# A change to a kernel

A Trainium2 kernel in raw Bass. Each change is traced through the code before it is run; then its result is given, and at the end why.

## The inputs

From the reference program:

~~~python
D_MODEL = 1024
BATCH = 1
SEQ = 256
DEPTH = 1
CHUNK = 64
GMLP_BLOCK = 128
GMLP_GROUPS = 4
GMLP_WIDTH = D_MODEL
GMLP_GROUP_DIM = GMLP_WIDTH // GMLP_GROUPS
SB_HEADS = 16
SB_HEAD_DIM = 64
SB_WIDTH = SB_HEADS * SB_HEAD_DIM
SB_QBLOCK = 128
D_FF = 2816
N_BRANCHES = 2
D_IN = 2 * GMLP_WIDTH + 3 * SB_WIDTH + N_BRANCHES * D_MODEL
EPS = 1e-6
DEPTH_2 = 2
N_MIXERS = 4
HEAD_DIM = 128
GLA_HEADS = 4
GLA_DK = D_MODEL // 2 // GLA_HEADS
GLA_DV = D_MODEL // GLA_HEADS
GLA_GATE_RANK = 16
GLA_GATE_NORMALIZER = 16.0
GLA_COLS = (GLA_HEADS * GLA_DK, GLA_HEADS * GLA_DK, GLA_HEADS * GLA_DV, GLA_HEADS * GLA_DV, GLA_GATE_RANK)
MOBA_HEADS = D_MODEL // HEAD_DIM
MOBA_BLOCK = 256
MOBA_TOPK = 3
MOBA_QCHUNK = 16
MOBA_COLS = (D_MODEL, D_MODEL, D_MODEL)
ROPE_THETA = 500000.0
ROPE_DIM = HEAD_DIM // 4
NEG_INF = -1e30
GDN_HEADS = D_MODEL // HEAD_DIM
GDN_DK = HEAD_DIM
GDN_WIDTH = GDN_HEADS * GDN_DK
GDN_CONV = 4
HGRN_HEADS = 8
HGRN_F_DIM = 128
def setup_inputs(seed=0):
    out = dict(first_inputs(seed))
    for name, value in second_inputs(seed + 1).items():
        if name != "x":
            out[name + "_2"] = value
    return out
def setup_inputs(seed=0):
    import zlib
    import numpy as np
    out = dict(_drawn_inputs(seed))
    spreads = {}
    factors = {'b_gate': 5.086,
     'gmlp_ln_g': 4.105,
     'gmlp_ln_b': 3.698,
     'ff2_norm': 2.933,
     'gla_b_gk_2': 8.0,
     'gla_norm_g_2': 8.0}
    for name, (base, spread) in spreads.items():
        noise = np.random.default_rng([zlib.crc32(name.encode()), seed]).standard_normal(out[name].shape)
        drawn = base * np.exp(spread * noise) if base else spread * noise
        out[name] = __import__('jax').numpy.asarray(drawn.astype(out[name].dtype))
    for name, factor in factors.items():
        out[name] = (out[name] * factor).astype(out[name].dtype)
    return out
~~~

## The kernel

This version passes the check below. Parts that the changes do not touch are left out, as marked.

~~~python
from contextlib import ExitStack
import numpy as np
import concourse.bass as bass
from concourse import mybir
F32 = mybir.dt.float32
FR = mybir.dt.float32r
I32 = mybir.dt.int32
ALU = mybir.AluOpType
ACT = mybir.ActivationFunctionType
AX = mybir.AxisListType.X
P = 128
D = 1024
FF = 2816
# ... lines 14 to 19 stand in the diff
CONSTS = 21
FIRST_EPS = 1e-6
LN_EPS = 1e-5
INV_FREQ = [float(v) for v in np.float32(500000.0) ** (-np.arange(0, 32, 2, dtype=np.float32) / np.float32(32))]
CBS = [(c0, min(512, FF - c0)) for c0 in range(0, FF, 512)]
def turn_pieces():
    rest, parts = 0.15915494309189533577, []
    for shift in (15, 28, 41, 54):
        part = np.floor(rest * 2.0 ** shift + 0.5) / 2.0 ** shift
        parts.append(float(part))
        rest -= part
    return parts
def advance(side):
    for g in list(side):
        if next(g, "end") == "end":
            side.remove(g)
def build(nc, x, ff1_norm, ff1_w_gate, ff1_w_up, ff1_w_down, mix_norm, w_in, b_gate, gmlp_ln_g, gmlp_ln_b,
          gmlp_w_s, gmlp_b_s, w_branch_a, w_branch_b, w_out, ff2_norm, ff2_w_gate, ff2_w_up, ff2_w_down,
          final_norm, positions, gla_w_in, gla_w_gk, gla_b_gk, gla_norm_g, gla_w_out, moba_w_in, moba_w_out,
          ffn_w_gu, ffn_w_down, ln_g, ln_b, out):
    ctx = ExitStack()
    with ctx:
        sems = {}
        def S(name):
            if name not in sems:
                sems[name] = ctx.enter_context(nc.semaphore("s_" + name))
            return sems[name]
# ... lines 47 to 49 left out
        raw = sb("raw", [P, NR, 1024])
        wh = sb("wh", [P, NS, 1024], FR)
        wl = sb("wl", [P, NS, 1024], FR)
        X = sb("X", [P, 2, D])
        XTH = sb("XTH", [P, 8, 256], FR)
        XTL = sb("XTL", [P, 8, 256], FR)
# ... lines 56 to 67 left out
        ps = ctx.enter_context(nc.psum_tensor("ps", [P, 8, 512], F32))
# ... lines 69 to 73 left out
        pos_i = st[:, 48:50].bitcast(I32)
# ... lines 75 to 77 left out
        gcol = st[:, 72:80]
# ... lines 79 to 116 left out
        with ExitStack() as phase:
# ... lines 118 to 122 left out
            OTH, OTL = [sb(n, [P, 8, 256], FR, phase) for n in ("OTH", "OTL")]
# ... lines 124 to 127 left out
        chunks, blocks = [], {}
        def block(name, w, c0, width, kts):
            per = min(kts, 1024 // width)
            at = len(chunks)
            for k0 in range(0, kts, per):
                n = min(per, kts - k0)
                src = w[k0 * P:(k0 + n) * P, c0:c0 + width].rearrange("(k p) n -> p k n", p=P)
# ... lines 135 to 171 left out
        for name, (b, at, end, width, kts) in blocks.items():
# ... lines 173 to 214 left out
        for half in range(2):
# ... lines 216 to 224 left out
        for half in range(2):
# ... lines 226 to 230 left out
        for key in (("la", 0), ("la", 1), "dec"):
# ... lines 232 to 258 left out
        def filled(key):
            return S("filled"), aux_table[key][1]
        def emptied(key):
            sem, count = aux_table[key][3]
            return S(sem), count
        def high(key):
            return S(f"hi{aux_table[key][0]}"), aux_table[key][4]
        def aux4(key):
            return ps[:, aux_bank(key), :].rearrange("p (k n) -> p k n", k=4)
        def rows(t):
            return slice(t * P, (t + 1) * P)
        def cols(half):
            return slice(512 * half, 512 * half + 512)
        def hsl(half):
            return slice(4 * half, 4 * half + 4)
        SCALED = (1, 2, 3)
        def load_chunk(e, j):
            src, n, width, k0 = chunks[j]
            if j >= NR:
                e.wait_ge(S("wl"), j - NR + 1)
# ... lines 279 to 290 stand in the diff
                    e.wait_ge(S(f"xg{t}{h}"), 7)
                    e.dma_start(out[0, rows(t), cols(h)], X[:, t, cols(h)]).then_inc(S("stored"), 16)
            e.wait_ge(S("stored"), 64)
        pe_seen = {"fills": 0}
        def pe_last_fill(key, ins):
            pe_seen["fills"] += 1
            assert aux_table[key][1] == pe_seen["fills"], key
            ins.then_inc(S("filled"), 1)
# ... lines 299 to 301 left out
        def pe_turn(e, key, srcs):
            pe_wait_free(e, key)
            for i, src in enumerate(srcs):
                ins = e.transpose(ps[:, aux_bank(key), i * P:(i + 1) * P], src, ident[:, :])
            pe_last_fill(key, ins)
        def pe_turn_x(e, stage, t, half):
            key = ("x", stage, t, half)
            if stage == 1:
                e.wait_ge(S("x1" if t else f"x0{half}"), 16)
            else:
                e.wait_ge(S(f"xg{t}{half}"), stage - 1)
            if stage in SCALED[1:]:
                pe_turn(e, key, [SC[:, 2 * t + half, rows(i)] for i in range(4)])
            else:
                pe_turn(e, key, [X[:, t, half * 512 + i * P:half * 512 + (i + 1) * P] for i in range(4)])
        def wait_parts(key_of):
            def wait(e, part, t, kt):
                if kt % 4 == 0:
                    if part == "h":
                        e.wait_ge(*high(key_of(t, kt // 4)))
                    else:
# ... lines 323 to 343 stand in the diff
                kt, w = k0 + c, slice(c * width, (c + 1) * width)
                if wait:
                    wait(e, "l", t, kt)
                ins = e.matmul(o, ll[:, kt, rows(t)], wh[:, s, w], start=False, stop=kt == kts - 1)
            if t == 1:
                ins.then_inc(S("used"), 1)
            elif j == end - 1:
                ins.then_inc(S("mm0"), 1)
        def pe_gemm(e, name, lh, ll, wait=None, tail=0):
            b, at, end, width, kts = blocks[name]
            tail = min(tail, end - at)
            for j in range(at, end - tail):
                for t in range(2):
                    yield t, j - at
                    pe_products(e, name, t, j, lh, ll, wait)
                yield None
            if tail:
                for t in range(2):
                    for j in range(end - tail, end):
                        yield t, j - at
                        pe_products(e, name, t, j, lh, ll, wait)
                yield None
        def pe_plain(e, name, lh, ll, wait=None, tail=0, side=()):
            for now in pe_gemm(e, name, lh, ll, wait, tail):
                if now is None:
# ... lines 369 to 376 stand in the diff
        def pe_last(e, name, lh, ll, stage, wait=None, tail=4):
            b, at, end, width, kts = blocks[name]
            for now in pe_gemm(e, name, lh, ll, wait, tail):
                if now == (1, end - at - 1) and stage in FIRST:
                    for t, h in FIRST[stage]:
                        pe_turn_x(e, stage, t, h)
                yield now
        def pe_ffn(e, f, stage, halves):
            HH, HL, SG, HB = ffn_tiles[f]
            def turn_h(cb, n):
                for t in range(2):
                    e.wait_ge(*ev(f"{f}u{512 * cb}", t))
                    pe_turn(e, ("h", f, cb, t), [HB[:, (2 * cb + t) % 4, rows(k)] for k in range(n // P)])
            wait_h = wait_parts(lambda t, cb: ("h", f, cb, t))
            before = None
            for cb, (c0, n) in enumerate(CBS):
                if cb == 0:
                    pe_first(e, f"{f}g0", stage, halves)
                else:
                    for i, now in enumerate(pe_gemm(e, f"{f}g{c0}", XTH, XTL)):
                        if now == (0, 1):
                            turn_h(*before)
                pe_plain(e, f"{f}u{c0}", XTH, XTL)
                before = (cb, n)
            for now in pe_gemm(e, f"{f}d0", HH, HL, wait_h):
                if now == (0, 1):
                    turn_h(*before)
            for now in pe_last(e, f"{f}d1", HH, HL, stage + 1, None, 5):
                if now == (0, 1) and f == "f1":
                    for t, h in EARLY:
                        pe_turn_x(e, 2, t, h)
        def pe_mixer(e):
            done = set()
            e.wait_ge(S("const"), CONSTS)
            def run(name, lh=XTH, ll=XTL, wait=None, tail=0, side=()):
# ... lines 412 to 417 left out
            def mix(half):
                for t in range(2):
                    key = ("mix", t, half)
                    pe_wait_free(e, key)
                    e.wait_ge(*emptied("ws"))
# ... lines 423 to 428 left out
            def turn_ya(half):
                for t in range(2):
                    e.wait_ge(*emptied(("mix", t, half)))
# ... lines 432 to 443 left out
            def attention():
# ... lines 445 to 450 left out
                def sums(k):
                    first, second = ps[:, 6, :].rearrange("p (a n) -> p a n", a=2), ps[:, 7, 256:512]
# ... lines 453 to 467 left out
                def scores(k):
                    key, m = ("z", k), k % 2
                    pe_wait_free(e, key)
                    e.wait_ge(*emptied(("qk", k)))
# ... lines 472 to 519 left out
            def wait_yb(e, part, t, kt):
                if t == 0:
                    e.wait_ge(S("yh" if part == "h" else "yl"), kt + 1)
# ... lines 523 to 527 left out
            for now in pe_gemm(e, "wb0", YBH, YBL, wait_yb):
# ... lines 529 to 538 left out
            for now in pe_gemm(e, "wo0", YAH, YAL, wait_parts(lambda t, half: ("m", t, half)), 4):
# ... lines 540 to 545 left out
        def pe_gla(e):
# ... lines 547 to 549 left out
            b, at, end, width, kts = blocks["low"]
            o, s = ps[0:16, bank_of("low", 0), 0:256], at % NS
            e.wait_ge(S(f"ev{bank_of('low', 0)}"), ev_count["low", 0] - 1)
            e.wait_ge(S("wl"), at + 1)
# ... lines 554 to 564 left out
            def gates():
# ... lines 566 to 598 left out
                def head_scores(h):
                    key = ("st", h)
                    pe_wait_free(e, key)
                    if h == 0:
                        for t in range(2):
                            e.wait_ge(*emptied(("qdt", t)))
                            e.wait_ge(*emptied(("kit", t)))
# ... lines 606 to 625 left out
                def head_out(h):
# ... lines 627 to 630 left out
                    e.wait_ge(*emptied(("kv", h)))
# ... lines 632 to 658 left out
            for now in pe_gemm(e, "go0", GTH, GTL, wait_parts(lambda t, half: ("o", t, half)), 4):
# ... lines 660 to 663 left out
        def pe_moba(e):
            done, pt, ot = set(), set(), set()
            def heads():
# ... lines 667 to 672 left out
                for i in range(8 + 1):
                    if i < 8:
                        m, key = i % 2, ("mz", i)
                        pe_wait_free(e, key)
                        e.wait_ge(*emptied(("mqk", i)))
# ... lines 678 to 694 left out
            def values():
                for h0 in range(0, 8, 2):
# ... lines 697 to 704 left out
                    for h in range(h0, h0 + 2):
                        e.wait_ge(*emptied(("mpt", h)))
# ... lines 707 to 713 left out
            def wait_ot(e, part, t, kt):
                if kt % 2 == 0 and t == 0:
                    e.wait_ge(S("vh" if part == "h" else "vl"), kt // 2 + 1)
            side = []
            pe_first(e, "mq0", 6, LAST[6])
            pe_plain(e, "mk0", XTH, XTL)
            done.add("mk0")
            side.append(heads())
            for name in ("mq1", "mk1", "mv0", "mv1"):
                pe_plain(e, name, XTH, XTL, side=side)
# ... lines 724 to 726 left out
            for now in pe_gemm(e, "mo0", OTH, OTL, wait_ot):
                if now is None:
                    advance(side)
                else:
                    while not {2 * now[1], 2 * now[1] + 1} <= ot:
                        advance(side)
            for now in pe_last(e, "mo1", OTH, OTL, 7):
                if now is None:
# ... lines 735 to 737 left out
        def pe_program(e):
            def idle(n):
                for _ in range(n):
                    e.matmul(ps[:, 6, 0:P], ident[:, :], ident[:, :], start=True, stop=True)
            e.wait_ge(S("const"), 2)
# ... lines 743 to 750 stand in the diff
            pe_gla(e)
            pe_ffn(e, "f3", 5, LAST[5])
            pe_moba(e)
            pe_ffn(e, "f4", 7, LAST[7])
        def act_program(e):
            at_chunk = {"next": 0, "step": 0, "own": 0, "rows": 0, "squares": None}
            def own(ins):
                at_chunk["own"] += 1
                ins.then_inc(S("act"), 1)
                return at_chunk["own"]
            def high_to(last):
                while at_chunk["next"] <= min(last, len(chunks) - 1):
                    j = at_chunk["next"]
                    m = chunks[j][1] * chunks[j][2]
                    if j >= NS:
                        e.wait_ge(S("used"), j - NS + 1)
                    e.wait_ge(S(f"raw{j % NR}"), 16 * (j // NR + 1))
                    e.activation(wh[:, j % NS, 0:m], raw[:, j % NR, 0:m], ACT.Copy).then_inc(S("wh"), 1)
                    at_chunk["next"] += 1
            def more():
                high_to(at_chunk["step"] + LEAD)
            def block(name, tail=0):
                b, at, end, width, kts = blocks[name]
                tail = min(tail, end - at)
                for j in range(at, end - tail):
                    high_to(j - 1 + LEAD)
                    at_chunk["step"] = j
# ... lines 778 to 781 left out
                if tail:
                    high_to(end - tail - 1 + LEAD)
                    yield 0
                    for j in range(end - tail, end - 2):
                        high_to(j + LEAD)
                    at_chunk["step"] = end - 1
                    yield 1
                    yield None
            def no_readout(name, tail=0, side=()):
                for t in block(name, tail):
                    if t is None:
                        advance(side)
# ... lines 794 to 807 stand in the diff
                e.wait_ge(*updated)
                if at_chunk["squares"] is not None:
                    e.wait_ge(*at_chunk["squares"])
                at_chunk["rows"] += half
                ins = e.activation(SQ, X[:, t, cols(half)], ACT.Square, accum_out=ss[:, 2 * t + half:2 * t + half + 1])
                if half == 0:
                    at_chunk["squares"] = (S("act"), own(ins))
                else:
                    ins.then_inc(S("sq"), 1)
                    at_chunk["squares"] = (S("sq"), at_chunk["rows"])
            def tables(name):
                e.preload_act_table_set(name)
            def first_x(stage):
                for r, h in FIRST.get(stage, ()):
                    split_x(stage, r, h)
            def ffn(f, stage, halves, rs_stage, side):
                HH, HL, SG, HB = ffn_tiles[f]
                left = list(halves)
                def split_h(cb, n):
                    for t in range(2):
                        key = ("h", f, cb, t)
                        m = n // P
                        split(key, HH[:, 4 * cb:4 * cb + m, rows(t)], aux4(key)[:, 0:m, :])
                before = None
                for cb, (c0, n) in enumerate(CBS):
                    name = f"{f}g{c0}"
                    steps = 0
                    for t in block(name, 4 if cb == 0 else 0):
# ... lines 836 to 841 left out
                        if cb == 0 and t == 0:
                            while left:
                                split_x(stage, *left.pop(0))
# ... lines 845 to 853 left out
                        e.activation(SG[:, t, 0:n], ps[:, bank_of(name, t), 0:n], ACT.Silu,
                                     scale=rs[:, t:t + 1] if rs_stage else 1.0).then_inc(ev(name, t)[0], 1)
# ... lines 856 to 879 left out
            def rotary():
                ang, a2, a1, a0, al, acc, pr, rd = [a[:, :, :] for a in rot]
                e.wait_ge(S("turns"), 1)
                e.activation(a1, pr, ACT.Sin, scale=6.2831854820251465).then_inc(S("sin"), 1)
                e.wait_ge(S("turns"), 2)
                e.activation(a0, a2, ACT.Sin, scale=6.2831854820251465).then_inc(S("cos"), 1)
# ... lines 886 to 889 left out
            def mixer():
                done = set()
                def plain(name, dst, half, side):
                    for t in block(name):
                        if t is None:
                            advance(side)
                        elif t == 0:
                            e.wait_ge(*product(name, t))
                            e.activation(dst[:, t, cols(half)], ps[:, bank_of(name, t), :], ACT.Copy,
                                         scale=rs[:, t:t + 1]).then_inc(ev(name, t)[0], 1)
                    done.add(name)
                def gelu(name, dst, half, t):
                    e.wait_ge(*product(name, t))
                    e.activation(dst[:, t, cols(half)], ps[:, bank_of(name, t), :], ACT.Gelu,
                                 scale=rs[:, t:t + 1]).then_inc(ev(name, t)[0], 1)
# ... lines 905 to 920 left out
                for t in block("u0"):
                    if t is not None:
                        if t == 0:
                            e.wait_ge(*emptied("ws"))
# ... lines 925 to 934 left out
                for t in block("q0"):
# ... lines 936 to 939 left out
                    elif t == 0:
                        e.wait_ge(*product("q0", 0))
                        e.activation(Q[:, 0, cols(0)], ps[:, bank_of("q0", 0), :], ACT.Copy,
                                     scale=rs[:, 0:1]).then_inc(ev("q0", 0)[0], 1)
# ... lines 944 to 946 left out
                def attention():
                    def copy_pair(k):
                        if k >= 2:
                            e.wait_ge(*filled(("z", k - 2)))
                        e.wait_ge(*filled(("qk", k)))
                        e.activation(QK[:, k % 2, :], ps[:, aux_bank(("qk", k)), :], ACT.Copy).then_inc(
# ... lines 953 to 955 left out
                    for k in range(8 + 1):
# ... lines 957 to 973 left out
                        if k < 8:
                            if k > 0:
                                e.wait_ge(S("spl"), k)
                            e.wait_ge(*emptied(("z", k)))
# ... lines 978 to 989 left out
                        if k < 8:
# ... lines 991 to 993 left out
                            e.activation(SPH[:, :], SP_, ACT.Copy).then_inc(S("sph"), 1)
                        more()
                        yield
                        if k > 0:
                            e.wait_ge(S("y"), k)
                            e.activation(YBH[:, k - 1, :], ps[:, 7, 0:256], ACT.Copy).then_inc(S("yh"), 1)
# ... lines 1000 to 1013 left out
                b, at, end, width, kts = blocks["wb0"]
# ... lines 1015 to 1038 left out
            def gla():
                done = set()
                def copy_first(name, dst, at):
                    e.wait_ge(*product(name, 0))
                    e.activation(dst[:, 0, at], ps[:, bank_of(name, 0), :], ACT.Copy).then_inc(ev(name, 0)[0], 1)
# ... lines 1044 to 1054 left out
                def gates():
                    yield
                    for t in range(2):
                        e.wait_ge(*emptied(("la", t)))
# ... lines 1059 to 1065 left out
                    e.wait_ge(*filled("dec"))
                    e.activation(DEC[:, :, :, :].rearrange("p t h c -> p (t h c)"), ps[:, aux_bank("dec"), 0:16],
                                 ACT.Exp).then_inc(emptied("dec")[0], 1)
# ... lines 1069 to 1071 left out
                    for t in range(2):
# ... lines 1073 to 1077 left out
                        e.wait_ge(*filled(("cum", t)))
                        e.activation(E1[:, 0, :], ps[:, b, :], ACT.Exp).then_inc(S("ecum"), 1)
                        e.activation(E1[:, 1, :], ps[:, b, :], ACT.Exp, scale=-1.0).then_inc(
                            emptied(("cum", t))[0], 1)
                        e.wait_ge(*filled(("suf", t)))
                        e.activation(KE[:, t, :], ps[:, b2, :], ACT.Exp).then_inc(emptied(("suf", t))[0], 1)
                        yield
                        for tag, dst in (("qdt", QDT), ("kit", KIT)):
                            e.wait_ge(*filled((tag, t)))
                            e.activation(dst[:, :, rows(t)], aux4((tag, t)), ACT.Copy).then_inc(
                                emptied((tag, t))[0], 1)
                        yield
                    def head_scores(h):
# ... lines 1091 to 1093 left out
                        e.wait_ge(*filled(("kv", h)))
                        e.activation(SS[:, m, 0, :], ps[:, aux_bank(("kv", h)), 0:256], ACT.Copy).then_inc(
# ... lines 1096 to 1127 left out
                for half in range(2):
                    name = f"gg{half}"
                    for t in block(name):
                        if t is None:
                            advance(side)
                        else:
                            e.wait_ge(*product(name, t))
                            e.activation(GG[:, t, cols(half)], ps[:, bank_of(name, t), :], ACT.Silu).then_inc(
# ... lines 1136 to 1145 left out
            def moba():
                done, pt, ot = set(), set(), set()
                parts = (slice(0, P), slice(P, 384))
                def copy_first(name, dst, half):
                    e.wait_ge(*product(name, 0))
                    e.activation(dst[:, 0, cols(half)], ps[:, bank_of(name, 0), :], ACT.Copy).then_inc(
                        ev(name, 0)[0], 1)
                def heads():
                    def copy_head(i):
                        if i >= 2:
                            e.wait_ge(*filled(("mz", i - 2)))
                        e.wait_ge(*filled(("mqk", i)))
                        e.activation(QKT[:, i % 2, :], ps[:, aux_bank(("mqk", i)), :], ACT.Copy).then_inc(
# ... lines 1159 to 1161 left out
                    for i in range(8 + 1):
# ... lines 1163 to 1168 left out
                        if i > 0:
                            key = ("mpt", i - 1)
                            e.wait_ge(*filled(key))
                            e.activation(PT[:, i - 1, :], ps[:, aux_bank(key), 0:384], ACT.Copy).then_inc(
# ... lines 1173 to 1183 left out
                def values():
                    for h0 in range(0, 8, 2):
# ... lines 1186 to 1188 left out
                        e.activation(OTH[:, h0:h0 + 2, :].rearrange("p a n -> p (a n)"), ps[:, 6 + h0 // 2 % 2, :],
                                     ACT.Copy).then_inc(S("vh"), 1)
# ... lines 1191 to 1193 left out
                for t in block("mq0", 4):
                    if t == 0:
                        for r, h in LAST[6]:
                            split_x(6, r, h)
# ... lines 1198 to 1203 left out
                for name, dst, half in (("mq1", MQ, 1), ("mk1", MK, 1), ("mv0", MV, 0), ("mv1", MV, 1)):
                    for t in block(name):
                        if t is None:
                            advance(side)
                        elif t == 0:
# ... lines 1209 to 1212 left out
                b, at, end, width, kts = blocks["mo0"]
                for j in range(at, end):
                    high_to(j - 1 + LEAD)
                    at_chunk["step"] = j
                    for _ in range(2):
                        while not {2 * (j - at), 2 * (j - at) + 1} <= ot:
                            advance(side)
                    advance(side)
                for t in block("mo1", 4):
                    if t is None:
                        advance(side)
                    elif t == 1:
                        first_x(7)
                while side:
                    advance(side)
            e.dma_start(SC[0:8, 0, 0:P], ff1_norm[0].rearrange("(k p) -> k p", p=P)).then_inc(S("grow"), 16)
            tables("silu_and_others")
# ... lines 1230 to 1239 stand in the diff
            ffn("f2", 3, LAST[3], 3, ())
            gla()
            tables("silu_and_others")
            ffn("f3", 5, LAST[5], 0, ())
            moba()
            tables("silu_and_others")
            ffn("f4", 7, LAST[7], 0, ())
        def dve_program(e):
            at_chunk = {"next": 0, "step": 0, "own": 0}
            def own(ins):
                at_chunk["own"] += 1
                ins.then_inc(S("dv"), 1)
            def wait_own():
                e.wait_ge(S("dv"), at_chunk["own"])
            def low_to(last):
                while at_chunk["next"] <= min(last, len(chunks) - 1):
                    j = at_chunk["next"]
                    m = chunks[j][1] * chunks[j][2]
                    e.wait_ge(S("wh"), j + 1)
                    e.tensor_tensor(wl[:, j % NS, 0:m], raw[:, j % NR, 0:m], wh[:, j % NS, 0:m].bitcast(F32),
                                    ALU.subtract).then_inc(S("wl"), 1)
                    at_chunk["next"] += 1
            def more():
                low_to(at_chunk["step"] + LEAD)
            def block(name, tail=0):
                b, at, end, width, kts = blocks[name]
                tail = min(tail, end - at)
                for j in range(at, end - tail):
                    low_to(j - 1 + LEAD)
                    at_chunk["step"] = j
# ... lines 1270 to 1273 left out
                if tail:
                    low_to(end - tail - 1 + LEAD)
                    yield 0
                    for j in range(end - tail, end - 2):
                        low_to(j + LEAD)
                    at_chunk["step"] = end - 1
# ... lines 1280 to 1282 left out
                for t in block(name, tail):
                    if t is None:
                        advance(side)
            def product_of(name, t):
                e.wait_ge(*product(name, t))
                return ps[:, bank_of(name, t), 0:blocks[name][3]]
# ... lines 1289 to 1303 stand in the diff
                for r, h in FIRST.get(stage, ()):
                    low_x(stage, r, h)
            def scaled_x(t, half):
                e.tensor_tensor(SC[:, 2 * t + half, :], X[:, t, cols(half)], gbc[:, cols(half)], ALU.mult).then_inc(
                    S(f"xg{t}{half}"), 1)
# ... lines 1309 to 1312 left out
            def full_rms(t):
                e.wait_ge(S("sq"), 6 + t + 1)
                own(e.tensor_scalar(rs[:, t:t + 1], ss[:, 2 * t:2 * t + 1], ss[:, 2 * t + 1:2 * t + 2], 1.0 / D,
                                    ALU.add, ALU.mult))
# ... lines 1317 to 1320 left out
                for half in range(2):
                    e.scalar_tensor_tensor(X[:, t, cols(half)], X[:, t, cols(half)], rs[:, t:t + 1], gbc[:, cols(half)],
                                           ALU.mult, ALU.mult).then_inc(S(f"xg{t}{half}"), 1)
            def layer_norm(name, t, half, stage):
                e.wait_ge(*ev(name, t))
                own(e.bn_stats(bn[:, t, half, :], X[:, t, cols(half)]))
# ... lines 1327 to 1333 left out
                for h in range(2):
                    own(e.scalar_tensor_tensor(X[:, t, cols(h)], X[:, t, cols(h)], mv[:, t, 0:1], gbc[:, cols(h)],
                                               ALU.subtract, ALU.mult))
# ... lines 1337 to 1339 left out
                for h in range(2):
                    e.scalar_tensor_tensor(X[:, t, cols(h)], X[:, t, cols(h)], rs[:, t:t + 1], bbc[:, cols(h)],
                                           ALU.mult, ALU.add).then_inc(S(f"xg{t}{h}"), 1)
            def residual(name, t, half, stage):
                o = product_of(name, t)
                e.scalar_tensor_tensor(X[:, t, cols(half)], X[:, t, cols(half)], ALPHA, o, ALU.mult, ALU.add).then_inc(
                    ev(name, t)[0], 1)
                layer_norm(name, t, half, stage)
            def ffn(f, stage, halves, side):
# ... lines 1349 to 1379 left out
                def down(half, t):
# ... lines 1381 to 1388 left out
                    e.scalar_tensor_tensor(X[:, t, cols(half)], o, 0.5, X[:, t, cols(half)], ALU.mult, ALU.add).then_inc(
# ... lines 1390 to 1414 left out
            def rotary():
                ang, a2, a1, a0, al, acc, pr, rd = [a[:, :, :] for a in rot]
                e.wait_ge(S("pos"), 16)
# ... lines 1418 to 1448 left out
                e.tensor_tensor(pr, acc, rd, ALU.subtract).then_inc(S("turns"), 1)
# ... lines 1450 to 1454 left out
                e.tensor_tensor(a2, acc, rd, ALU.subtract).then_inc(S("turns"), 1)
# ... lines 1456 to 1461 left out
            def mixer():
                done = set()
                def second(name, dst, half):
                    o = product_of(name, 1)
                    e.tensor_scalar(dst[:, 1, cols(half)], o, rs[:, 1:2], None, ALU.mult).then_inc(ev(name, 1)[0], 1)
# ... lines 1467 to 1505 left out
                e.wait_ge(*filled("ws"))
                e.tensor_copy(WT[:, :, :], aux4("ws")).then_inc(emptied("ws")[0], 1)
                def mixed(half):
                    for t in range(2):
                        key = ("mix", t, half)
                        e.wait_ge(*filled(key))
# ... lines 1512 to 1519 left out
                        ins.then_inc(emptied(key)[0], 1)
# ... lines 1521 to 1538 left out
                def attention():
                    yield
                    for k in range(8 + 1):
# ... lines 1542 to 1546 left out
                        if k > 0:
                            z = Z[:, (k - 1) % 2, :].rearrange("p (a n) -> p a n", a=2)
                            first = ps[:, 6, :].rearrange("p (a n) -> p a n", a=2)
# ... lines 1550 to 1552 left out
                            e.tensor_tensor(z[:, :, 256:384], z[:, :, 256:384], second, ALU.subtract).then_inc(
                                S("cumz"), 1)
                        if k < 8:
# ... lines 1556 to 1558 left out
                            e.wait_ge(*filled(key))
                            e.scalar_tensor_tensor(Z[:, k % 2, :].rearrange("p (a n) -> p a n", a=2), ps[:, 4:6, 0:384],
                                                   0.125, neg[:, :].unsqueeze(1).broadcast_to([P, 2, 384]),
                                                   ALU.mult, ALU.add).then_inc(emptied(key)[0], 1)
# ... lines 1563 to 1572 left out
                        if k < 8:
                            e.wait_ge(S("sph"), k + 1)
                            e.tensor_tensor(SPL[:, :], SP_, SPH[:, :].bitcast(F32), ALU.subtract).then_inc(S("spl"), 1)
                        more()
                        yield
                        if k > 0:
                            e.wait_ge(S("yh"), k)
                            e.tensor_tensor(YBL[:, k - 1, :], ps[:, 7, 0:256], YBH[:, k - 1, :].bitcast(F32),
                                            ALU.subtract).then_inc(S("yl"), 1)
# ... lines 1582 to 1586 left out
                def gate(name, dst, half, bias, t):
                    o = product_of(name, t)
                    e.scalar_tensor_tensor(dst[:, t, cols(half)], o, rs[:, t:t + 1], bias[:, cols(half)],
                                           ALU.mult, ALU.add).then_inc(ev(name, t)[0], 1)
# ... lines 1591 to 1600 left out
                def gated(name, dst, tag, half, t):
                    o = product_of(name, t)
                    e.wait_ge(S(f"gate_{tag}"), t + 1)
                    e.tensor_tensor(dst[:, t, cols(half)], o, dst[:, t, cols(half)], ALU.mult).then_inc(
# ... lines 1605 to 1612 left out
                def merged(half, t):
# ... lines 1614 to 1616 left out
                    e.tensor_tensor(GB[:, t, cols(half)], GB[:, t, cols(half)], GA[:, t, cols(half)], ALU.add).then_inc(
# ... lines 1618 to 1622 left out
                b, at, end, width, kts = blocks["wb0"]
# ... lines 1624 to 1639 left out
                def out_rows(half, t):
                    name = f"wo{half}"
                    o = product_of(name, t)
                    e.tensor_tensor(X[:, t, cols(half)], o, X[:, t, cols(half)], ALU.add).then_inc(ev(name, t)[0], 1)
# ... lines 1644 to 1657 left out
            def gla():
                done = set()
                def copy_second(name, dst, at):
                    o = product_of(name, 1)
                    e.tensor_copy(dst[:, 1, at], o).then_inc(ev(name, 1)[0], 1)
# ... lines 1663 to 1675 left out
                def gates():
                    yield
                    for t in range(2):
                        key = ("la", t)
                        e.wait_ge(*filled(key))
# ... lines 1681 to 1687 left out
                        e.tensor_scalar(LA[:, t, :], LA[:, t, :], 1.0 / 16.0, None, ALU.mult).then_inc(S("la"), 1)
# ... lines 1689 to 1693 left out
                    for t in range(2):
                        e.wait_ge(S("ecum"), t + 1)
                        e.wait_ge(*ev("gq", t))
                        e.scalar_tensor_tensor(QG[:, t, :], QG[:, t, :], 128.0 ** -0.5, E1[:, 0, :],
                                               ALU.mult, ALU.mult).then_inc(S("qd"), 1)
                        e.wait_ge(*emptied(("suf", t)))
                        e.wait_ge(*ev("gk", t))
                        e.tensor_tensor(KE[:, t, :], KG[:, t, :], KE[:, t, :], ALU.mult).then_inc(S("ke"), 1)
                        e.wait_ge(S("ke"), t + 1)
                        e.tensor_tensor(KG[:, t, :], KG[:, t, :], E1[:, 1, :], ALU.mult).then_inc(S("ki"), 1)
                        yield
                        yield
                    def head_scores(h):
# ... lines 1707 to 1710 left out
                        e.wait_ge(*filled(key))
                        e.tensor_scalar(STm[:, m, :, :].rearrange("p a b -> p (a b)"), ps[:, aux_bank(key), 0:P],
                                        BIG, -BIG, ALU.min, ALU.max).then_inc(emptied(key)[0], 1)
                        e.wait_ge(*emptied(key))
# ... lines 1715 to 1720 left out
                        e.wait_ge(*filled(key))
                        e.wait_ge(S("state0"), h + 1)
                        e.wait_ge(*emptied("dec"))
                        e.scalar_tensor_tensor(SS[:, m, 1, :], SS[:, m, 0, :], DEC[:, 0, h, 1:2], ps[:, 6, 0:256],
                                               ALU.mult, ALU.add).then_inc(S("kv6"), 1)
                        e.wait_ge(S("kv6"), h + 1)
                        e.scalar_tensor_tensor(SS[:, m, 2, :], SS[:, m, 1, :], DEC[:, 1, h, 0:1],
                                               ps[:, aux_bank(key), 256:512], ALU.mult, ALU.add).then_inc(
                            emptied(key)[0], 1)
                    def head_out(h):
# ... lines 1731 to 1733 left out
                        for t in range(2):
                            i = 4 * t + h
                            e.wait_ge(S("orr"), 2 * h + t + 1)
                            e.scalar_tensor_tensor(O[:, t, vs], ps[:, 7, 256 * t:256 * t + 256], OS[:, i, 1:2],
                                                   gbc[:, vs], ALU.mult, ALU.mult).then_inc(S("og"), 1)
                    def half_out(half):
                        e.wait_ge(S("og"), 4 * half + 4)
                        for t in range(2):
                            e.wait_ge(*ev(f"gg{half}", t))
                            e.tensor_tensor(O[:, t, cols(half)], O[:, t, cols(half)], GG[:, t, cols(half)],
                                            ALU.mult).then_inc(S("oo"), 1)
# ... lines 1745 to 1780 left out
            def moba():
# ... lines 1782 to 1784 left out
                def copy_second(name, dst, half):
                    o = product_of(name, 1)
                    e.tensor_copy(dst[:, 1, cols(half)], o).then_inc(ev(name, 1)[0], 1)
# ... lines 1788 to 1805 left out
                def heads():
                    scale = 128.0 ** -0.5
                    yield
                    for i in range(8 + 1):
                        m = i % 2
                        if i < 8:
                            key = ("mz", i)
                            e.wait_ge(*filled(key))
                            if i >= 2:
                                e.wait_ge(*filled(("mpt", i - 2)))
                            e.scalar_tensor_tensor(PR[:, m, :], ps[:, aux_bank(key), 0:384], scale, neg2[:, :],
                                                   ALU.mult, ALU.add).then_inc(emptied(key)[0], 1)
                            e.wait_ge(*emptied(key))
# ... lines 1819 to 1821 left out
                            e.tensor_scalar(mx[:, i, 2:4], mx[:, i, 0:2], -1.0, None, ALU.mult).then_inc(S("mx"), 1)
# ... lines 1823 to 1839 left out
                def values():
                    for h0 in range(0, 8, 2):
# ... lines 1842 to 1844 left out
                        top = OTH[:, h0:h0 + 2, :].rearrange("p a n -> p (a n)")
                        e.tensor_tensor(OTL[:, h0:h0 + 2, :].rearrange("p a n -> p (a n)"), ps[:, 6 + h0 // 2 % 2, :],
                                        top.bitcast(F32), ALU.subtract).then_inc(S("vl"), 1)
# ... lines 1848 to 1850 left out
                for t in block("mq0", 4):
# ... lines 1852 to 1854 left out
                    elif t == 1:
# ... lines 1856 to 1863 left out
                for name, dst, half, count in (("mq1", MQ, 1, 2), ("mk1", MK, 1, 3), ("mv0", MV, 0, None),
                                               ("mv1", MV, 1, None)):
                    for t in block(name):
                        if t is None:
                            advance(side)
                        elif t == 1:
# ... lines 1870 to 1875 left out
                b, at, end, width, kts = blocks["mo0"]
                for j in range(at, end):
                    low_to(j - 1 + LEAD)
                    at_chunk["step"] = j
                    while not {2 * (j - at), 2 * (j - at) + 1} <= ot:
# ... lines 1881 to 1885 left out
                for t in block("mo1", 4):
                    if t is None:
                        advance(side)
                    else:
                        if t == 1:
                            first_x(7)
# ... lines 1892 to 1901 stand in the diff
            gla()
            ffn("f3", 5, LAST[5], ())
            moba()
            ffn("f4", 7, LAST[7], ())
        def pool_program(e):
            count = {"const": 0, "own": 0}
# ... lines 1908 to 1920 left out
            def load_g(src):
                e.dma_start(gbc[:, :], src).then_inc(S("gbc"), 16)
            def load_b(src):
                e.dma_start(bbc[:, :], src).then_inc(S("bbc"), 16)
            def recip_sqrt(dst, src, scale, eps, n):
                own(e.tensor_scalar(dst, src, scale, eps, ALU.mult, ALU.add))
# ... lines 1927 to 1933 left out
            def layer_norm(stage):
                for t in range(2):
                    e.wait_ge(S("agg"), 2 * (stage - 5) + t + 1)
                    e.tensor_tensor(rs[:, t:t + 1], rs[:, t:t + 1], mhalf[:, 0:1], ALU.pow).then_inc(S(f"rs{t}"), 1)
                    e.wait_ge(S(f"rs{t}"), stage)
# ... lines 1939 to 1946 stand in the diff
            fill(neg[:, :], 0.0)
            keep(neg[:, 0:128], ALU.is_ge, -1, -1, 1, P, NEG)
            keep(neg[:, 256:384], ALU.is_ge, -1, -1, 1, P, NEG)
            fill(neg2[:, :], 0.0)
            keep(neg2[:, 0:128], ALU.is_ge, 0, 1, -1, P, NEG)
# ... lines 1952 to 1955 left out
            fill(sufL[:, :], 1.0)
            keep(sufL[:, :], ALU.is_ge, -1, 1, -1, P, 0.0)
            fill(sufL[64:128, 0:64], 0.0)
            fill(chones[:, :], 0.0)
            fill(chones[0:64, 0:1], 1.0)
# ... lines 1961 to 1966 stand in the diff
                for h in range(2):
                    e.wait_ge(S(f"xg{t}{h}"), 1)
            rms(2)
            load_g(gmlp_ln_g[0].rearrange("g c -> (g c)").partition_broadcast(P))
            load_b(gmlp_ln_b[0].rearrange("g c -> (g c)").partition_broadcast(P))
            wraw = U[:, 0, 0:512].rearrange("p (g s) -> p g s", g=4)
            e.dma_start(wraw, gmlp_w_s[0].rearrange("g t s -> t g s")).then_inc(S("wraw"), 16)
            e.dma_start(bs[:, :], gmlp_b_s[0].rearrange("g t -> t g"), allow_slow_non_contiguous=True).then_inc(
# ... lines 1975 to 2043 left out
~~~

## The check

Each version is built for the chip and then run in the instruction-level simulator with its race detector on. The run must end, and the outputs must be finite and agree with the reference within bounds. A version can fail by a data race, a semaphore race, a deadlock, NaN or inf, wrong values, a read of memory that it has not written, or a refusal by the build. The simulator fills memory that was never written with NaN and refuses most reads of bytes that still belong to an earlier tile.

## Change 1, to the kernel above

~~~diff
--- before.py
+++ after.py
@@ -14,6 +14,7 @@
 NR = 5
 NS = 6
 LEAD = NS - 1
+HALVES = 4
 NEG = -1e30
 BIG = 3.0e38
 ALPHA = 4.0 ** 0.25
@@ -279,12 +280,18 @@
             e.dma_start(raw[:, j % NR, 0:n * width].rearrange("p (k n) -> p k n", k=n), src).then_inc(
                 S(f"raw{j % NR}"), 16)
         def sp_program(e):
+            def load_half(j, h):
+                src = chunks[j][0]
+                e.dma_start(raw[:, j, cols(h)], src[:, h, :]).then_inc(S(f"raw{j}" if h else f"raw{j}first"), 16)
             e.dma_start(X[:, 0, cols(0)], x[0, 0:P, cols(0)]).then_inc(S("x00"), 16)
-            load_chunk(e, 0)
+            load_half(0, 0)
             e.dma_start(X[:, 0, cols(1)], x[0, 0:P, cols(1)]).then_inc(S("x01"), 16)
-            load_chunk(e, 1)
+            load_half(0, 1)
+            for j in range(1, HALVES):
+                for h in range(2):
+                    load_half(j, h)
             e.dma_start(X[:, 1, :], x[0, P:2 * P, :]).then_inc(S("x1"), 16)
-            for j in range(2, len(chunks)):
+            for j in range(HALVES, len(chunks)):
                 load_chunk(e, j)
             for t in range(2):
                 for h in range(2):
@@ -323,21 +330,31 @@
                         e.wait_ge(*emptied(key_of(t, kt // 4)))
             return wait
         def wait_x(stage):
-            return wait_parts(lambda t, half: ("x", stage, t, half))
+            whole = wait_parts(lambda t, half: ("x", stage, t, half))
+            def wait_first(e, part, t, kt):
+                if t == 0 and kt < 2:
+                    e.wait_ge(S("x_high" if part == "h" else "x_low"), kt + 1)
+                else:
+                    whole(e, part, t, 0 if t == 0 and kt == 2 else kt)
+            return wait_first if stage == 1 else whole
         def pe_products(e, name, t, j, lh, ll, wait):
             b, at, end, width, kts = blocks[name]
             s, (_, n, _, k0) = j % NS, chunks[j]
             o = ps[:, bank_of(name, t), 0:width]
             if k0 == 0 and ev_count[name, t] > 1:
                 e.wait_ge(S(f"ev{bank_of(name, t)}"), ev_count[name, t] - 1)
-            if t == 0:
-                e.wait_ge(S("wh"), j + 1)
             for c in range(n):
                 kt, w = k0 + c, slice(c * width, (c + 1) * width)
+                if t == 0 and j < HALVES:
+                    e.wait_ge(S("wh" if c else "wh_first"), j + 1)
+                elif t == 0 and c == 0:
+                    e.wait_ge(S("wh"), j + 1)
                 if wait:
                     wait(e, "h", t, kt)
                 e.matmul(o, lh[:, kt, rows(t)], wh[:, s, w], start=kt == 0, stop=False)
-                if t == 0 and c == 0:
+                if t == 0 and j < HALVES:
+                    e.wait_ge(S("wl" if c else "wl_first"), j + 1)
+                elif t == 0 and c == 0:
                     e.wait_ge(S("wl"), j + 1)
                 e.matmul(o, lh[:, kt, rows(t)], wl[:, s, w], start=False, stop=False)
             for c in range(n):
@@ -369,8 +386,6 @@
                     advance(side)
         def pe_first(e, name, stage, halves):
             for now in pe_gemm(e, name, XTH, XTL, wait_x(stage), 4):
-                if now == (0, 1) and stage == 1:
-                    pe_turn_x(e, 1, 0, 1)
                 if now == (0, 3):
                     for t, h in halves:
                         pe_turn_x(e, stage, t, h)
@@ -743,8 +758,8 @@
             idle(3)
             e.wait_ge(S("grow"), 16)
             e.transpose(ps[:, 7, 0:8], SC[0:8, 0, 0:P], ident[0:8, 0:8]).then_inc(S("gturn"), 1)
-            pe_turn_x(e, 1, 0, 0)
-            idle(3)
+            for h in range(2):
+                pe_turn_x(e, 1, 0, h)
             pe_ffn(e, "f1", 1, [(1, 0), (1, 1)])
             pe_mixer(e)
             pe_ffn(e, "f2", 3, LAST[3])
@@ -794,14 +809,15 @@
             def split(key, dst, src):
                 e.wait_ge(*filled(key))
                 e.activation(dst, src, ACT.Copy).then_inc(high(key)[0], 1)
+            def high_x(key, k):
+                return e.activation(XTH[:, k, rows(key[2])], aux4(key)[:, k % 4, :], ACT.Copy, scale=gcol[:, k:k + 1])
             def split_x(stage, t, half):
                 key = ("x", stage, t, half)
                 if stage == 1:
                     e.wait_ge(*filled(key))
-                    for i in range(4):
-                        k = 4 * half + i
-                        ins = e.activation(XTH[:, k, rows(t)], aux4(key)[:, i, :], ACT.Copy, scale=gcol[:, k:k + 1])
-                    ins.then_inc(high(key)[0], 1)
+                    for k in range(4 * half, 4 * half + 4):
+                        turned = high_x(key, k)
+                    turned.then_inc(high(key)[0], 1)
                     return
                 split(key, XTH[:, hsl(half), rows(t)], aux4(key))
             def squares(t, half, *updated):
@@ -1230,10 +1246,23 @@
             e.wait_ge(S("gturn"), 1)
             e.activation(gcol, ps[:, 7, 0:8], ACT.Copy).then_inc(S("gcol"), 1)
             e.wait_ge(S("gcol"), 1)
-            split_x(1, 0, 0)
-            high_to(1)
+            def high_half(j, h):
+                e.wait_ge(S(f"raw{j}" if h else f"raw{j}first"), 16)
+                e.activation(wh[:, j % NS, cols(h)], raw[:, j, cols(h)], ACT.Copy).then_inc(S("wh" if h else "wh_first"), 1)
+            key = ("x", 1, 0, 0)
+            e.wait_ge(*filled(key))
+            for k in range(2):
+                high_x(key, k).then_inc(S("x_high"), 1)
+                high_half(0, k)
+            high_x(key, 2)
+            high_x(key, 3).then_inc(high(key)[0], 1)
+            for h in range(2):
+                high_half(1, h)
             split_x(1, 0, 1)
-            high_to(3)
+            for j in range(2, HALVES):
+                for h in range(2):
+                    high_half(j, h)
+            at_chunk["next"] = HALVES
             ffn("f1", 1, [(1, 0), (1, 1)], 1, [rotary_steps()])
             mixer()
             tables("silu_and_others")
@@ -1289,15 +1318,17 @@
             def low(key, dst, src, top):
                 e.wait_ge(*high(key))
                 e.tensor_tensor(dst, src, top.bitcast(F32), ALU.subtract).then_inc(emptied(key)[0], 1)
+            def low_piece(key, k):
+                at = XTH[:, k, rows(key[2])]
+                return e.scalar_tensor_tensor(XTL[:, k, rows(key[2])], aux4(key)[:, k % 4, :], gcol[:, k:k + 1],
+                                              at.bitcast(F32), ALU.mult, ALU.subtract)
             def low_x(stage, t, half):
                 key = ("x", stage, t, half)
                 if stage == 1:
                     e.wait_ge(*high(key))
-                    for i in range(4):
-                        k = 4 * half + i
-                        ins = e.scalar_tensor_tensor(XTL[:, k, rows(t)], aux4(key)[:, i, :], gcol[:, k:k + 1],
-                                                     XTH[:, k, rows(t)].bitcast(F32), ALU.mult, ALU.subtract)
-                    ins.then_inc(emptied(key)[0], 1)
+                    for k in range(4 * half, 4 * half + 4):
+                        turned = low_piece(key, k)
+                    turned.then_inc(emptied(key)[0], 1)
                     return
                 low(key, XTL[:, hsl(half), rows(t)], aux4(key), XTH[:, hsl(half), rows(t)])
             def first_x(stage):
@@ -1892,10 +1923,26 @@
                         residual("mo1", t, 1, 7)
                 while side:
                     advance(side)
-            low_x(1, 0, 0)
-            low_to(1)
+            def low_half(j, h):
+                top = wh[:, j % NS, cols(h)]
+                e.wait_ge(S("wh" if h else "wh_first"), j + 1)
+                e.tensor_tensor(wl[:, j % NS, cols(h)], raw[:, j, cols(h)], top.bitcast(F32), ALU.subtract).then_inc(
+                    S("wl" if h else "wl_first"), 1)
+            key = ("x", 1, 0, 0)
+            for k in range(2):
+                e.wait_ge(S("x_high"), k + 1)
+                low_piece(key, k).then_inc(S("x_low"), 1)
+                low_half(0, k)
+            e.wait_ge(*high(key))
+            low_piece(key, 2)
+            low_piece(key, 3).then_inc(emptied(key)[0], 1)
+            for h in range(2):
+                low_half(1, h)
             low_x(1, 0, 1)
-            low_to(3)
+            for j in range(2, HALVES):
+                for h in range(2):
+                    low_half(j, h)
+            at_chunk["next"] = HALVES
             ffn("f1", 1, [(1, 0), (1, 1)], [rotary()])
             mixer()
             ffn("f2", 3, LAST[3], ())
@@ -1939,8 +1986,6 @@
             fill(ident[:, :], 0.0)
             keep(ident[:, :], ALU.not_equal, 0, 1, -1, P, 1.0)
             fill(mhalf[:, :], -0.5)
-            e.dma_start(pos_i, positions.rearrange("o (t p) -> p (o t)", p=P),
-                        allow_slow_non_contiguous=True).then_inc(S("pos"), 16)
             fill(ones[:, :], 1.0)
             fill(tri[:, :], 1.0)
             keep(tri[:, :], ALU.is_ge, 0, 1, -1, P, 0.0)
@@ -1961,6 +2006,8 @@
             fill(chones[64:128, 1:2], 1.0)
             assert count["const"] == CONSTS
             e.wait_ge(S("wl"), 5)
+            e.dma_start(pos_i, positions.rearrange("o (t p) -> p (o t)", p=P),
+                        allow_slow_non_contiguous=True).then_inc(S("pos"), 16)
             load_g(mix_norm[0].partition_broadcast(P))
             rms(1)
             for t in range(2):
~~~

### Trace

1. Hunks in order.
- `HALVES = 4` is added.
- SP: `load_half` splits chunks 0 to 3 into halves on `raw{j}first` and `raw{j}`. The `x1` load follows them.
- PE: `wait_first` uses `x_high` and `x_low`. `pe_products` waits on `wh_first`/`wl_first` for half 0 and `wh`/`wl` for half 1.
- PE: the turn of `(1,0,1)` moves out of `pe_first` to before `pe_ffn`, and the second `idle(3)` goes.
- ACT: `high_x` is factored out; the prelude gains `high_half` and single pieces.
- DVE: `low_piece` is factored out; the prelude gains `low_half`.
- Pool: the `pos` DMA moves behind `e.wait_ge(S("wl"), 5)`.

2. Shapes. `f1g0` has c0 = 0 and width 512, so `per = min(8, 1024 // 512) = 2` and its four chunks hold two k-tiles each. `src[:, h, :]` is [128, 512], and so is `raw[:, j, cols(h)]`. That `f1g0` owns chunks 0 to 3 depends on the `block` calls, which are left out. The prelude and the tail of 4 in `pe_first` agree with it.

3. Do the load semaphores keep their counts? `raw0` gets 16 from half 1 of chunk 0, and the next load into slot 0 is chunk 5, whose reader waits for `16 * (5 // 5 + 1) = 32`. Half 0 counts only on `raw0first`, so no wait mixes two DMAs in flight. `load_chunk(5)` waits for `wl >= 1`, which half 1 of chunk 0 gives on DVE after half 0 was subtracted on the same FIFO queue. DVE's half-0 subtract itself waited for `wh_first`, so ACT's read of that half is over too. Slot 0 is free by then.

4. Weight counts. For j = 0..3 each of `wh_first`, `wh`, `wl_first`, `wl` rises by one per chunk. After the prelude `wh` = `wl` = 4 and `at_chunk["next"] = HALVES`, so chunk 4 raises them to 5, as every later wait `j + 1` expects. On PE at j = 0, c = 0 waits for `wh_first >= 1` and `wl_first >= 1`; c = 1 waits for `wh >= 1` and `wl >= 1`. At j = 3 the numbers are 4. The third matmul loop reads `wh` again, already waited for. With tail 4 all of t = 0 is issued before t = 1, so t = 1 needs no weight wait. At j = 4 the old branch applies.

5. Activation pieces on PE. For t = 0, kt = 0 waits for `x_high >= 1` and `x_low >= 1`, and kt = 1 waits for 2. At kt = 2, `whole(e, part, t, 0)` waits for `high` and `emptied` of `("x", 1, 0, 0)`, which come from piece 3 on ACT and DVE. Piece 2 precedes it on those strict FIFO queues, so kt = 3 needs none. kt = 4 waits for half 1 through `whole`. For t = 1 the plain rule holds. The counts on `hi` and the emptied semaphore remain one per key.

6. Does DVE read written operands? `low_piece(key, 0)` reads `gcol`, the aux bank and XTH after `x_high >= 1`; ACT raised that after its own wait on `gcol`. `low_piece(key, 2)` follows `e.wait_ge(*high(key))`. XTL pieces 0 and 1 are signalled by `x_low`, and pieces 2 and 3 by the emptied increment. All are written before PE reads.

7. The early turn. The fill order was (0,0), (0,1), (1,0), (1,1) and still is, so the assert in `pe_last_fill` holds. `pe_turn_x(e, 1, 0, 1)` waits for `x01` and then calls `pe_wait_free`. Its aux bank must not be 7, where ACT may still be reading the turned `ff1_norm`: formerly the gemm's wait on `high` ordered that read. `aux_bank` is assigned in lines left out. The old first turn followed the gain transpose with no wait on `gcol` and preceded idle writes to bank 6, so that first key sits in neither 6 nor 7. Nothing printed places the second key in 7. This remains unseen rather than shown faulty.

8. Can the new order hang? SP issues x00, half (0,0), x01, half (0,1), then the rest, with no waits before chunk 5. ACT waits on the x00 turn, `raw0first`, `raw0`, and so on; PE needs only x00, x01, `const` and `grow` for both turns. DVE follows ACT and neither waits on PE's products in the prelude. The turns of (1,0) and (1,1) at `now == (0, 3)` wait for `x1` and free aux banks, all fed by preludes that do not depend on them. No cycle.

9. The moved `pos` load needs `wl = 5`. Could DVE block in `rotary` on `pos` before doing chunk 4? `block("f1g0", 4)` runs an empty first loop and then `low_to(end - tail - 1 + LEAD)`, which is `low_to(4)`, before its first yield. ACT's `high_to(4)` likewise precedes its yield. Chunk 4 uses slots `raw` 4 and `wh` 4, needing no release. Unless the left-out start of `ffn` advances the side first, `pos` is issued and `rotary` proceeds.

10. A PSUM question remains: ACT's `high_x(key, 1)` and DVE's `low_piece(key, 0)` read the same bank and partitions, in different columns. ACT goes on after `x_high = 1` without waiting for `x_low`, so no semaphore orders the two reads. The Trainium skill's PSUM page says that two engines reading one bank and quadrant at once collide on silicon. This is a genuine exposure. In time, ACT does `high_half(0, 0)` over 512 elements between its pieces 0 and 1, about 0.6 µs, while DVE's 128-column piece is shorter. For piece 1, DVE first does `low_half(0, 0)`, about 0.65 µs, while ACT does piece 1 and another 512-element copy, about 0.9 µs; DVE's piece ends near that point, close but likely before `high_x(key, 2)`. As data accesses these are two reads, which corrupt nothing by order alone.

11. Step 7 needs no change for the removed idles: they wrote scratch in bank 6 and signalled nothing. The 3-D slices give `scalar_tensor_tensor` one PSUM tensor input, and the `gcol` column is a pointer scalar, so the operands are legal.

12. Counts, data order and progress close on the printed lines. The riskiest new access is DVE's piece read beside ACT's next read of the same bank. No semaphore closes it; what separates them is the 512-column `high_half(0, k)` between ACT's pieces, and both accesses only read. The forecast leans to a pass, with a bank conflict as the main alternative.

Verdict before the run: it passes the check (chance of passing: 67 in 100).

### Result

The version failed with a data race.

~~~text
PsumBankConflict: PSUM bank conflict (core 0): DVE READ(ps) and the earlier Activation READ(ps) both use PSUM bank 4, partitions 0-31, and nothing orders them: the earlier instruction is Activation instruction #5 and engine DVE is only synchronized with Activation instructions through #3.
Prior Instruction I-8290 : ACT Activation out=[dt.float32r@XTH_set+256:[[2048, 128], [1, 128]]] in=[dt.float32@ps_set+2176:[[4096, 128], [1, 128]], 0, dt.float32@st_set+73:[[96, 128], [1, 1]], 0] func=ActivationFunctionType.Copy  update:S[s_x_high]++1
Current Instruction I-10264 : DVE TensorScalarPtr wait:S[s_x_high]>=1 out=[dt.float32r@XTL_set:[[2048, 128], [1, 128]]] in=[dt.float32@ps_set+2048:[[4096, 128], [1, 128]], dt.float32@st_set+72:[[96, 128], [1, 1]], dt.float32@XTH_set:[[2048, 128], [1, 128]]] op0=AluOpType.mult reverse0=False op1=AluOpType.subtract reverse1=False apply_transpose=False is_tensor_scalar_addr=False is_scalar_tensor_tensor=True is_tensor_tensor_scan=False negate_second_output=False  update:S[s_x_low]++1
~~~

## Trying a fix

Step 10 found it: Activation #5 is `high_x(key, 1)` (ps+2176), DVE's read at ps+2048 is `low_piece(key, 0)`, both in bank 4; `x_high` 1 covers Activation only through #3. ACT must await `x_low` 1, then 2, before its next piece, which keeps the pieces.

~~~diff
--- before.py
+++ after.py
@@ -1255,4 +1255,5 @@
                 high_x(key, k).then_inc(S("x_high"), 1)
                 high_half(0, k)
+                e.wait_ge(S("x_low"), k + 1)
             high_x(key, 2)
             high_x(key, 3).then_inc(high(key)[0], 1)
~~~

DVE's pieces 0 and 1 now precede ACT's next reads of bank 4, and `high(key)` still orders pieces 2 and 3. No cycle arises: `low_piece(key, k)` needs only `x_high` k + 1 and `low_half(0, 0)` only `wh_first` 1, both raised before the matching ACT wait. No count changes. What stays open is a fault hidden behind this one, such as the left-out bank of the early second turn or the moved `pos` load; a pass is likelier. Chance of passing: 82 in 100.

The patched version passed the check.

The pass confirms that ACT's waits on `x_low` order both pairs: piece 0 on DVE before `high_x(key, 1)`, and piece 1 before `high_x(key, 2)`; the patched version was not run on a chip. The patch cures the fault and keeps the halves and the pieces. It gives up ACT's freedom to run ahead of DVE's reads; the second wait also holds ACT behind `low_half(0, 0)`. No other printed place needs mending.

## Why change 1 failed

The rule, from the message: two engines may not use one PSUM bank and the same partitions unless something orders them, and two reads count. Before the change DVE's `e.wait_ge(*high(key))` came after all four ACT pieces of the key. The Trainium skill's PSUM page says a ScalarE read colliding with a VectorE read raises `PSUM_COLLISION` and mostly returns wrong data. Whether these two reads overlap in time on a chip was not measured.

The trace in hindsight. Step 10 found the pair and then let it go; step 12 repeats "No semaphore closes it" and still forecasts a pass. Two things were assumed. First, estimated times stood in for an order, though the check asks for ordering. Second, "two reads, which corrupt nothing by order alone" sets aside what the PSUM page says of colliding reads.

The printed code sufficed: a DVE wait that one ACT piece satisfies, a further ACT piece through the same `aux4(key)`, and no ACT wait on `x_low`.

For the later pair, DVE's piece 1 against `high_x(key, 2)`, "close but likely before" was no margin to lean on, and the reported pair, which the trace gave more room, failed all the same.

To carry over. When work that two engines share in one PSUM bank is cut into pieces, check that the first engine's next read or write of that bank is ordered with the second engine's access for the earlier piece, wherever both touch the same 32-partition quadrant. Here that is ScalarE's next read against VectorE's read of the earlier piece. Disjoint columns, read-only access and estimated durations do not order them.
